# A change to a kernel

A Trainium2 kernel in raw Bass. Each change is traced through the code before it is run; then its result is given, and at the end why.

## The inputs

From the reference program:

~~~python
D_MODEL = 1024
BATCH = 1
SEQ = 512
DEPTH = 1
MIX_WIDTH = D_MODEL
MOBA_WIDTH = MIX_WIDTH // 2
MOBA_HEAD_DIM = 64
MOBA_HEADS = MOBA_WIDTH // MOBA_HEAD_DIM
MOBA_BLOCK = 256
MOBA_TOPK = 3
QUERY_CHUNK = 128
GDN_WIDTH = MIX_WIDTH - MOBA_WIDTH
GDN_HEAD_DIM = 128
GDN_HEADS = GDN_WIDTH // GDN_HEAD_DIM
GDN_CONV = 4
GDN_CHUNK = 64
IN_SPLITS = (MOBA_WIDTH,) * 4 + (GDN_WIDTH,) * 4 + (GDN_HEADS, GDN_HEADS)
IN_WIDTH = sum(IN_SPLITS)
RMS_EPS = 1e-6
NEG_INF = -1e30
A_HEADS = 4
A_DK = 128
A_DV = 128
A_CHUNK = 64
A_QK_W = A_HEADS * A_DK
A_V_W = A_HEADS * A_DV
B_HEADS = 8
B_KV_GROUPS = 2
B_HPG = B_HEADS // B_KV_GROUPS
B_HEAD_DIM = 64
B_Q_W = B_HEADS * B_HEAD_DIM
B_KV_W = B_KV_GROUPS * B_HEAD_DIM
CMP_LEN = 32
CMP_STRIDE = 16
CMP_HIDDEN = 256
SEL_LEN = 64
SEL_TOPK = 16
WINDOW = 512
Q_BLOCK = 128
FORCE_SCORE = 1e4
NEG = -1e30
ROPE_THETA = 500000.0
ROT_DIM = B_HEAD_DIM // 4
D_FF = 4 * D_MODEL
EPS = 1e-6
N_IN = int(sum(IN_SIZES))
def setup_inputs(seed=0):
    out = dict(first_inputs(seed))
    for name, value in second_inputs(seed + 1).items():
        if name != "x":
            out[name + "_2"] = value
    return out
def setup_inputs(seed=0):
    import zlib
    import numpy as np
    out = dict(_drawn_inputs(seed))
    spreads = {}
    factors = {'norm1_g_2': 5.4,
     'lb_param_2': 2.814,
     'hgrn_norm_g_2': 8.0,
     'cmp_pe_k_2': 8.0,
     'cmp_pe_v_2': 38.128,
     'cmp_w1_k_2': 2.87,
     'cmp_w2_k_2': 2.875,
     'norm2_g_2': 14.184,
     'final_g_2': 7.791}
    for name, (base, spread) in spreads.items():
        noise = np.random.default_rng([zlib.crc32(name.encode()), seed]).standard_normal(out[name].shape)
        drawn = base * np.exp(spread * noise) if base else spread * noise
        out[name] = __import__('jax').numpy.asarray(drawn.astype(out[name].dtype))
    for name, factor in factors.items():
        out[name] = (out[name] * factor).astype(out[name].dtype)
    return out
~~~

## The kernel

This version passes the check below. Parts that the changes do not touch are left out, as marked.

~~~python
from contextlib import ExitStack
import numpy as np
import concourse.bass as bass
from concourse import mybir
F32 = mybir.dt.float32
F32R = mybir.dt.float32r
I32 = mybir.dt.int32
ALU = mybir.AluOpType
ACT = mybir.ActivationFunctionType
AX = mybir.AxisListType.X
P = 128
T = 512
NT = T // P
D = 1024
KD = D // P
NC = 512
# ... lines 17 to 49 left out
SLAB_O1 = SLAB_Q1 + Q1_SLABS
SLAB_B2 = SLAB_O1 + O1_SLABS
SLAB_AI = SLAB_B2 + B2_SLABS
# ... lines 53 to 110 left out
def slab_units(w):
    k, n = w.shape
    w = np.pad(w, ((0, 0), (0, NC - n))) if n < NC else w
    return w.reshape(k // (2 * P), 2, P, NC).transpose(0, 2, 1, 3).reshape(-1, P, 2 * NC)
def by_partition(v):
    return v.reshape(-1, P).T
def two_blocks(nc, units, consts, params, x, w_ba, norm_post, final_g, positions, pe_kv, w1_kv, w2_kv, out):
# ... lines 118 to 122 left out
    with ctx:
# ... lines 124 to 130 left out
        raw = sb("w_raw", [P, RING, 2, NC], F32, 16)
        w_hi = sb("w_hi", [P, PARTS, 2, NC], F32R, 32)
        w_lo = sb("w_lo", [P, PARTS, 2, NC], F32R, 40)
# ... lines 134 to 144 left out
        PA = sb("token_major", [P, 3, NT, NC], F32, 136)
# ... lines 146 to 176 left out
        mixed = sb("mixed", [P, NT, D], F32, 96)
        post_w = sb("norm_post_sb", [P, D], F32, 196)
        acc = [nc.alloc_psum_tensor(f"acc{b}", [P, NC], F32) for b in range(4)]
        aux = [nc.alloc_psum_tensor(f"aux{b}", [P, NC], F32) for b in range(4)]
# ... lines 181 to 190 left out
        acc_out = [sem(f"acc_out{b}") for b in range(4)]
        dve = sem("dve_step")
        flipped = sem("flipped")
        flip_hi = sem("flip_hi")
        flip_lo = sem("flip_lo")
# ... lines 196 to 219 left out
        def weight_piece(pe, unit, j, b, k0, hi, lo, slab, first, last, tokens_out, halves=(0, 1)):
# ... lines 221 to 225 left out
            for kk in halves:
                k = k0 + kk
                cols = slice(b * P, (b + 1) * P)
                if tokens_out:
                    w = (w_hi[:, slot, kk], w_lo[:, slot, kk])
                    a = (hi[:, k, cols], lo[:, k, cols])
                    done = split_product(pe, acc[b][:], a, w, first and kk == 0, last and kk == 1)
                else:
                    w = (w_hi[:, slot, kk, cols], w_lo[:, slot, kk, cols])
                    a = (hi[:, k], lo[:, k])
                    done = split_product(pe, acc[b][:], w, a, first and kk == 0, last and kk == 1)
# ... lines 237 to 250 left out
            def fill(n):
                end = min(at[0] + int(2 * n), 8 * units)
                while at[0] < end:
                    p, half = divmod(at[0], 2)
                    j, b = divmod(p, 4)
                    halves = (0, 1) if half == 0 and at[0] + 2 <= end else (half,)
                    weight_piece(pe, unit + j, j, b, 2 * j, hi, lo, slab, j == 0, j == units - 1, tokens_out, halves)
                    at[0] += len(halves)
# ... lines 259 to 264 left out
        def flip_chunk(pe, source, k, n):
            if n >= 4:
                pe.wait_ge(flip_lo, n - 3)
# ... lines 268 to 276 left out
        def weight_unit(pe, unit, j, hi, lo, slab, tokens_out, count):
            pe.wait_ge(flip_lo, count + 2 * j + 2)
            for b in range(4):
                weight_piece(pe, unit + j, j, b, 2 * j, hi, lo, slab, j == 0, j == UPS - 1, tokens_out)
        def opening_slab(pe, unit, slab, tokens_out, count, chunk_ready, rows):
# ... lines 282 to 284 left out
            pe.wait_ge(flip_lo, count + 2)
# ... lines 286 to 292 left out
            pe.wait_ge(flip_lo, count + KD)
# ... lines 294 to 301 left out
        def flip_lo_chunk(eng, hi, lo, k, count, weight):
            eng.wait_ge(flip_hi, count + k + 1)
            nc.vector.scalar_tensor_tensor(out=lo[:, k], in0=aux[k % 4][:], scalar=weight(k),
                                           in1=hi[:, k].bitcast(F32), op0=ALU.mult,
                                           op1=ALU.subtract).then_inc(flip_lo, 1)
# ... lines 307 to 310 left out
        FLIP2 = FLIP_MIXED + KD
        FLIP_A, FLIP_B = FLIP2 + KD, FLIP2 + KD + 4
# ... lines 313 to 322 left out
        def rstd_diagonal(step):
            for t in range(NT):
                done = nc.vector.tensor_scalar(diag[:, t * P:(t + 1) * P], ident, rstd[:, t:t + 1], None, ALU.mult)
# ... lines 326 to 335 left out
        ss, rstd, tmp4 = small(0, 4), small(4, 4), small(8, 4)
# ... lines 337 to 341 left out
        half_ss, eps_col, deviation = small(340, 8), small(365, 1), small(366, 4)
# ... lines 343 to 352 left out
        STEPS = H1 * NT
# ... lines 354 to 359 left out
        def attention_on_tensor(pe, first, steps, B, score, values, fill, opening=lambda n: None):
# ... lines 361 to 416 left out
        def attention_on_vector(eng, first, steps, B, step, stage, parts, opened, bias, gate, result, beside):
# ... lines 418 to 433 left out
            def finish(n):
                m = n % 16
                eng.wait_ge(probs, first + n + 1)
                step(nc.vector.reciprocal(rs8[:, m:m + 1], psum_[:, m:m + 1]))
# ... lines 438 to 458 left out
        names = ("x_squares ba_split ba_product ba_row_out ba_flipped ba_tanh ba_in ba_exps "
# ... lines 460 to 462 left out
                 "o_ready o_out o_square z_silu mixed_squares post_done go_done ").split()
        on = {n: sem(n) for n in names}
# ... lines 465 to 476 left out
        moba_banks = Banks([aux[0], acc[0], aux[1], acc[1]], [aux[2], acc[2]], [aux[3], acc[3]], pr1, pt1)
        PB2 = sb("feature_major_2", [P, 16, T], F32, 96)
        PA2 = sb("token_major_2", [P, 3, NT, NC], F32, 128)
# ... lines 480 to 519 left out
        sq4 = sb("half_squares", [P, NC], F32, 196)
# ... lines 521 to 546 left out
        def hgrn_head_on_tensor(pe, h, fill):
            KD, KT, QL, KL = (HB[f"{n}{h % 2}"] for n in ("KD", "KT", "QL", "KL"))
# ... lines 549 to 590 left out
        BRANCH_STEPS = 2 * STEPS
# ... lines 592 to 594 left out
        def branches_on_tensor(pe, fill):
            scores_to, flips_to, values_to = [aux[0], aux[1]], aux[2], aux[3]
            def scores(n):
                if n >= BRANCH_STEPS:
                    return
                branch, k, g, t, h = branch_step(n)
                if n % 8 == 0:
                    pe.wait_ge(q_staged, SELECTED // 8 + n // 8 + 1)
                if n >= 2:
                    pe.wait_ge(biased, SELECTED + n - 1)
                w = (t + 1) * P
                q = q_st2[h][:, k % 2, t * P:(t + 1) * P]
                nc.tensor.matmul(scores_to[h][:, :w], q, ks2[:, branch, g, :w], start=True, stop=False)
                nc.tensor.matmul(scores_to[h][:, :w], q, kt2[:, branch, g, :w], start=False,
                                 stop=True).then_inc(scored, 1)
            def flip(n):
                branch, k, g, t, h = branch_step(n)
                pe.wait_ge(values_used, SELECTED + n + 2)
                if n:
                    pe.wait_ge(probs_out, SELECTED + n)
                for j in range(t + 1):
                    done = nc.tensor.transpose(flips_to[:, j * P:(j + 1) * P], pr2[:, h, j * P:(j + 1) * P], ident)
                done.then_inc(probs_flipped, 1)
            def weigh(pair):
                branch, k, g, t, h = branch_step(2 * pair)
                pe.wait_ge(probs_out, SELECTED + 2 * pair + 2)
                pe.wait_ge(values_used, SELECTED + 2 * pair + 3)
                a = branch * P + g * DH
                for j in range(t + 1):
                    for h in range(2):
                        done = nc.tensor.matmul(values_to[h * DH:(h + 1) * DH, 0:P], VSW[:, j, a:a + DH],
                                                pt2[:, h, j * P:(j + 1) * P], start=j == 0, stop=j == t)
                done.then_inc(weighed, 1)
            scores(0)
            for n in range(BRANCH_STEPS):
                scores(n + 1)
                fill(n)
                if n and n % 2 == 0:
                    weigh(n // 2 - 1)
                flip(n)
            weigh(BRANCH_STEPS // 2 - 1)
        def branches_on_scalar(act, beside):
            def move(n):
                branch, k, g, t, h = branch_step(n)
                w = (t + 1) * P
                act.wait_ge(probs_flipped, SELECTED + n + 1)
                nc.scalar.activation(pt2[:, h, :w], aux[2][:, :w], ACT.Copy).then_inc(probs_out, 1)
            for n in range(BRANCH_STEPS + 1):
                if n < BRANCH_STEPS:
                    branch, k, g, t, h = branch_step(n)
                    w, m = (t + 1) * P, n % 16
                    act.wait_ge(biased, SELECTED + n + 1)
                    if n >= 16:
                        act.wait_ge(values_used, SELECTED + n - 16 + 2)
                    nc.scalar.activation(pr2[:, h, :w], pr2[:, h, :w], ACT.Exp, scale=-1.0, bias=nmin[:, m:m + 1],
                                         accum_out=psum_[:, m:m + 1]).then_inc(probs, 1)
                if n:
                    move(n - 1)
                beside(n)
        def branches_on_vector(eng, step, stage, bias, gate, beside):
            def negate(n):
                branch, k, g, t, h = branch_step(n)
                w, m = (t + 1) * P, n % 16
                eng.wait_ge(scored, SELECTED + n + 2)
                if n >= 2:
                    eng.wait_ge(probs_flipped, SELECTED + n - 1)
                alone(eng)
                nc.vector.tensor_tensor_reduce(
                    out=pr2[:, h, :w], in0=aux[h][:, :w], in1=bias[:, T - w:], scale=1.0, scalar=3.0e38,
                    op0=ALU.add, op1=ALU.min, accum_out=nmin[:, m:m + 1]).then_inc(biased, 1)
            def scale_probs(n):
                branch, k, g, t, h = branch_step(n)
                w, m = (t + 1) * P, n % 16
                eng.wait_ge(probs, SELECTED + n + 1)
                step(nc.vector.reciprocal(rs8[:, m:m + 1], psum_[:, m:m + 1]))
                nc.vector.tensor_scalar(pr2[:, h, :w], pr2[:, h, :w], rs8[:, m:m + 1], gate(branch, 2 * k + h, t),
                                        ALU.mult, ALU.mult).then_inc(values_used, 1)
            def add_values(pair):
                branch, k, g, t, h = branch_step(2 * pair)
                y = YT[:, k, t * P:(t + 1) * P]
                eng.wait_ge(weighed, SELECTED + pair + 1)
                done = nc.vector.tensor_tensor(y, y, aux[3][:, 0:P], ALU.add)
# ... lines 677 to 682 stand in the diff
                        done = stage(n // 8 + 1, n % 8 - 1)
                        if n % 8 < 4:
# ... lines 685 to 692 stand in the diff
        def pe_second(pe):
            pe.wait_ge(flip_hi, FLIP2 - 2)
            pe.wait_ge(flip_lo, FLIP2 - 2)
            for t in range(NT):
                pe.wait_ge(on["post_done"], t + 1)
                for k in range(2):
                    done = nc.tensor.transpose(aux[k][:, t * P:(t + 1) * P], residual_chunk(t, k), ident)
# ... lines 700 to 707 stand in the diff
            fill(2)
            pe.wait_ge(on["post_done"], 3 * NT)
            flip_chunk(pe, residual_chunk, 4, FLIP2 + 4)
            flip_chunk(pe, residual_chunk, 5, FLIP2 + 5)
            pe.wait_ge(flip_lo, FLIP2 + 4)
            for k in (6, 7):
                fill(1)
                flip_chunk(pe, residual_chunk, k, FLIP2 + k)
            fill(2)
            pe.wait_ge(flip_lo, FLIP2 + 6)
            fill(4)
            pe.wait_ge(flip_lo, FLIP2 + 8)
            fill(1)
            pe.wait_ge(diag_ready, 2)
            nc.tensor.matmul(aux[0][:], const("ones"), diag[:], start=True, stop=True).then_inc(row_summed, 1)
            fill(3)
            weight_slab(pe, U_B2 + UPS, ht_hi, ht_lo, SLAB_B2 + 1, False)
            weight_slab(pe, U_AI, ht_hi, ht_lo, SLAB_AI, True)
            for b in range(4):
                pe.wait_ge(acc_out[b], SLAB_Q2)
            for h in range(HG):
                hgrn_head_on_tensor(pe, h, slab_in_pieces(pe, h * UPS + U_Q2, ht_hi, ht_lo, h + SLAB_Q2, h >= 2))
            fill = slab_in_pieces(pe, U_GATE, ht_hi, ht_lo, SLAB_GATE, False)
            fill(1)
            pe.wait_ge(on["rot_used"], N_ROPED)
            rotate(pe, aux[0], ROPED[-1])
            fill(12)
            def hidden_products(kv):
                for ab in range(2):
                    pe.wait_ge(w1_in[ab], 16 * (kv + 1))
                    for lp in range(8):
                        for hh in range(2):
                            done = nc.tensor.matmul(hid_bank[kv][hid_rows[hh], 0:P],
                                                    xc[:, kv, ab, lp].rearrange("p g c -> p (g c)")
                                                    [:, ab:ab + 2 * CMP_C - 1],
                                                    w1[:, ab, lp, hh * P:(hh + 1) * P],
                                                    start=ab == 0 and lp == 0, stop=ab == 1 and lp == 7)
                    done.then_inc(w1_used, 1)
            def hidden_flip(kv):
                pe.wait_ge(on["hid_out"], 2 * kv + 1)
                nc.tensor.transpose(hid_bank[kv][:, P:2 * P], hraw[kv][:], ident).then_inc(w1_used, 1)
            pe.wait_ge(on["cmp_blocks"], 1)
            hidden_products(0)
            fill(1)
            hidden_flip(0)
            fill(2)
            pe.wait_ge(on["ya_ready"], 1)
            pe.wait_ge(on["hid_out"], 2)
            flip_on_tensor(pe, lambda t, k: AG[:, t, k * P:(k + 1) * P], 4, FLIP_A)
            pe.wait_ge(on["cmp_blocks"], 2)
            pe.wait_ge(on["rot_used"], N_ROPED + 1)
            pe.wait_ge(flip_lo, FLIP_A + 2)
            hidden_products(1)
            pe.wait_ge(flip_lo, FLIP_A + 3)
            pe.wait_ge(w2_in, 16)
            for hh in range(2):
                done = nc.tensor.matmul(aux[2][:, 0:2 * CMP_C], w2[:, 0, hh], hid[:, 0, hh], start=hh == 0,
                                        stop=hh == 1)
            done.then_inc(on["cmp_kv"], 1)
            gates = [slab_in_pieces(pe, U_GATE + UPS * n, ht_hi, ht_lo, SLAB_GATE + n, False)
                     for n in range(1, GATE_SLABS)]
            gates[0](1)
            hidden_flip(1)
            pe.wait_ge(flip_lo, FLIP_A + 4)
            pe.wait_ge(on["cmp_z"], 1)
            for t in range(NT):
                for c in range(4):
                    if t == 2 and c == 0:
                        pe.wait_ge(on["hid_out"], 4)
                    o = aux[t // 2][:].rearrange("p (t g c k) -> p t c g k", t=2, g=2, c=4)[:, t % 2, c]
                    done = nc.tensor.matmul(o, PB2[:, 8 + c, t * P:(t + 1) * P], kcz[:], start=True, stop=True)
                if t % 2:
                    done.then_inc(on["c_scores"], 1)
            pe.wait_ge(on["hid4_ready"], 1)
            for g in range(2):
                for hh in range(2):
# ... lines 784 to 815 left out
            with pe.Fori(0, 2) as s:
                weight_slab(pe, s * 2 + (U_BR + 4), yb_hi, yb_lo, s + (SLAB_BR + 2), False, units=2,
                            operand=(flip_lo, FLIP_B))
# ... lines 819 to 872 left out
        def act_second(act):
            act.dma_start(pos[:], positions).then_inc(pos_in, 16)
            flip_hi_part(act, ht_hi, 4, FLIP2, lambda k: param("norm1", k))
            act.wait_ge(on["post_done"], 12)
            for t in range(NT):
                nc.scalar.activation(xn[:, t], X[:, t], ACT.Square,
                                     accum_out=ss[:, t:t + 1]).then_inc(on["x2_squares"], 1)
                if t == 1:
                    flip_hi_part(act, ht_hi, 6, FLIP2, lambda k: param("norm1", k), first=4)
                if t == 2:
                    flip_hi_part(act, ht_hi, 7, FLIP2, lambda k: param("norm1", k), first=6)
            flip_hi_part(act, ht_hi, KD, FLIP2, lambda k: param("norm1", k), first=7)
            act.wait_ge(on["x2_squares"], NT)
            nc.scalar.activation(deviation, ss, ACT.Sqrt, scale=1.0 / D,
# ... lines 887 to 899 left out
            for b in range(4):
                wait_bank(act, b, SLAB_AI, U_AI + UPS - 1)
                nc.scalar.activation(VH[:, b], acc[b][:], ACT.Copy, scale=rstd[:, b:b + 1]).then_inc(acc_out[b], 1)
# ... lines 903 to 909 left out
            for h in range(HG):
# ... lines 911 to 913 left out
                for b in range(4):
                    wait_bank(act, b, h + SLAB_Q2, h * UPS + (U_Q2 + UPS - 1))
                    if h >= 2:
                        nc.scalar.activation(PA2[:, h - 1, b], acc[b][:], ACT.Copy,
                                             scale=rstd[:, b:b + 1]).then_inc(acc_out[b], 1)
                    else:
                        nc.scalar.activation(PB2[:, h * 4 + (8 + b)], acc[b][:], ACT.Copy).then_inc(acc_out[b], 1)
# ... lines 921 to 934 left out
            nc.scalar.activation(small(364, 1), rstd[:, 0:1], ACT.Gelu_apprx_tanh, scale=0.0)
# ... lines 936 to 998 left out
            with act.Fori(0, FF_HALVES) as f:
                with act.Fori(0, FF1_SLABS) as i:
                    for b in range(4):
                        act.wait_ge(on["fflo_s"], f * 16 + i * 4 + 1)
                        wait_bank(act, b, f * SLABS_HALF + i + SLAB_FF, f * U_HALF + i * UPS + (U_FF + UPS - 1))
                        nc.scalar.activation(ff_r[:, b], acc[b][:], ACT.Relu).then_inc(acc_out[b], 1)
# ... lines 1005 to 1008 left out
            nc.scalar.activation(small(364, 1), rstd[:, 0:1], ACT.Sqrt, scale=0.0)
            def squares_of_half(n, t):
                act.wait_ge(acc_out[t], SLAB_END - 1 + n)
                nc.scalar.activation(sq4[:], X[:, t, n * NC:(n + 1) * NC], ACT.Square,
                                     accum_out=half_ss[:, 4 * n + t:4 * n + t + 1]).then_inc(on["x4_squares"], 1)
                act.wait_ge(on["x4_squares"], n * (NT + t) + t + 1)
            def first_half_scaled(t):
                act.wait_ge(on["last_scale"], t + 1)
                nc.scalar.activation(xn[:, t, 0:NC], xn[:, t, 0:NC], ACT.Copy,
# ... lines 1018 to 1020 left out
            for t in range(NT):
                squares_of_half(1, t)
                nc.scalar.activation(deviation[:, t:t + 1], half_ss[:, 4 + t:5 + t], ACT.Sqrt, scale=1.0 / D,
# ... lines 1024 to 1028 left out
        def dve_second(eng, step):
            V = nc.vector
            def mean_root(squares):
                eng.wait_ge(squares, NT)
                step(V.tensor_scalar(ss, ss, 1.0 / D, EPS, ALU.mult, ALU.add))
                rsqrt(step, ss, rstd, tmp4)
# ... lines 1035 to 1054 left out
            for k in range(2, KD):
                flip_lo_chunk(eng, ht_hi, ht_lo, k, FLIP2, lambda k: param("norm1", k))
            eng.wait_ge(on["x2_squares"], NT + 1)
            step(V.reciprocal(rstd, deviation))
            rstd_diagonal(step)
            rstd_row(eng, 1)
            def feature_slab_out(i):
                for b in range(4):
                    wait_bank(eng, b, i + SLAB_B2, i * UPS + (U_B2 + UPS - 1))
                    V.tensor_tensor(PB2[:, i * 4 + b], acc[b][:], R[:], ALU.mult).then_inc(acc_out[b], 1)
# ... lines 1065 to 1087 left out
            def hgrn_gates_on_vector(h):
                B, E, KD, KT, QL, KL = HB["B"], HB["E"], *(HB[f"{n}{h % 2}"] for n in ("KD", "KT", "QL", "KL"))
# ... lines 1090 to 1192 left out
            def scale_gate(n, b, gate, at):
                wait_bank(eng, b, SLAB_GATE + n, U_GATE + UPS * n + UPS - 1)
                V.tensor_tensor(gate[:, at + b], acc[b][:], R[:], ALU.mult).then_inc(acc_out[b], 1)
# ... lines 1196 to 1238 left out
            for a in range(2):
# ... lines 1240 to 1244 left out
                step(V.reciprocal(sm16, sm16))
# ... lines 1246 to 1262 left out
            def branch_a_out(s, b):
# ... lines 1264 to 1267 left out
                V.scalar_tensor_tensor(out=chunk, in0=chunk, scalar=1.0, in1=acc[b][:], op0=ALU.add,
# ... lines 1269 to 1280 left out
            def low_part(k):
                eng.wait_ge(flip_hi, FLIP_B + k + 1)
                V.tensor_tensor(yb_lo[:, k], YT[:, k], yb_hi[:, k].bitcast(F32), ALU.subtract).then_inc(flip_lo, 1)
# ... lines 1284 to 1296 left out
            with eng.Fori(0, 2) as s:
                for b in range(4):
                    both = gate_b[:, s * 4 + b]
                    wait_bank(eng, b, s + (SLAB_BR + 2), s * 2 + (U_BR + 5))
                    V.scalar_tensor_tensor(out=TM[:, b % 2], in0=both, scalar=1.0, in1=acc[b][:], op0=ALU.add,
# ... lines 1302 to 1307 left out
            def add_to_residual(slab, last_unit, n, scale=None):
                for b in range(4):
                    wait_bank(eng, b, slab, last_unit)
                    cols = X[:, b, n * NC:(n + 1) * NC] if isinstance(n, int) else X[:, b, bass.ts(n, NC)]
                    if scale is None:
                        V.tensor_tensor(cols, cols, acc[b][:], ALU.add).then_inc(acc_out[b], 1)
                    else:
                        V.scalar_tensor_tensor(out=cols, in0=acc[b][:], scalar=scale[:, b:b + 1], in1=cols,
# ... lines 1316 to 1321 left out
            step(V.tensor_tensor(ff_scale, rstd, rstd, ALU.mult))
# ... lines 1323 to 1337 left out
            for t in range(NT):
                eng.wait_ge(acc_out[t], SLAB_END - 1)
                step(V.tensor_tensor(xn[:, t, 0:NC], X[:, t, 0:NC], fin_w[:, 0:NC], ALU.mult))
            new = slice(NC, D)
            def add_half(t):
                wait_bank(eng, t, SLAB_END - 1, N_UNITS - 1)
                V.scalar_tensor_tensor(out=X[:, t, new], in0=acc[t][:], scalar=ff_scale[:, t:t + 1], in1=X[:, t, new],
                                       op0=ALU.mult, op1=ALU.add).then_inc(acc_out[t], 1)
            def scaled(t):
                eng.wait_ge(on["x4_squares"], NT + 2 * t + 2)
                V.reciprocal(last_y[t], deviation[:, t:t + 1]).then_inc(on["last_scale"], 1)
# ... lines 1349 to 1356 left out
            V.tensor_scalar(xn[:, NT - 1, 0:NC], xn[:, NT - 1, 0:NC], last_y[NT - 1], None,
# ... lines 1358 to 1406 left out
        def _(pool):
            def split(unit, i, j, reused, pieces):
# ... lines 1409 to 1417 left out
                else:
                    for kk in range(2):
                        for first in (0, NC // 2):
                            cols = slice(first, first + NC // 2)
# ... lines 1422 to 1536 left out
        def _(pe):
# ... lines 1538 to 1581 left out
            def last_tile_output(n):
                if n == 0:
                    new_values_on_tensor(pe, NT - 1)
                    pe.wait_ge(acc_out[0], SLAB_O1)
                if n == 1:
                    output_on_tensor(pe, NT - 1, aux[3]).then_inc(on["o_ready"], 1)
                    for b in range(1, 4):
                        pe.wait_ge(acc_out[b], SLAB_O1)
# ... lines 1590 to 1593 left out
                pair, g = n // 8, n // NT % 2
                if n == 0:
                    pe.wait_ge(first_turned, 32)
                if n == 8:
                    pe.wait_ge(others_turned, 3 * 32)
                q = q_st1[pair % 2][:, g, tokens]
                nc.tensor.matmul(bank, q, ks1[:, key_slot[pair], g, :w], start=True, stop=False)
                return nc.tensor.matmul(bank, q, kt1[:, pair, g, :w], start=False, stop=True)
            attention_on_tensor(pe, MOBA, STEPS, moba_banks, moba_score,
                                lambda n, j: V1[:, j, n // NT * DH:(n // NT + 1) * DH], output_read,
                                last_tile_output)
            pe.wait_ge(on["go_done"], NT)
            pe.wait_ge(values_used, MOBA + STEPS + 1)
            flip_on_tensor(pe, lambda t, k: PA[:, 1 + k // 4, t, (k % 4) * P:(k % 4 + 1) * P], KD, FLIP_MIXED)
            with pe.Fori(0, O1_SLABS) as i:
                weight_slab(pe, i * UPS + U_O1, ht_hi, ht_lo, i + SLAB_O1, True, operand=(flip_lo, FLIP_MIXED))
            pe_second(pe)
        def delta_tile_on_scalar(act, n, beside_root, beside_level=lambda m: None, beside_values=lambda: None):
            act.wait_ge(on["row_sums"], n + 1)
            nc.scalar.activation(G["EG"][:], aux[0][:], ACT.Exp).then_inc(on["e_ready"], 1)
            act.wait_ge(on["dec_in"], n + 1)
            nc.scalar.activation(G["DEC"][:], G["DEC"][:], ACT.Exp).then_inc(on["dec_ready"], 1)
            beside_root()
            act.wait_ge(on["t0"], n + 1)
            nc.scalar.activation(G["TB"][:], as_blocks(aux[0]), ACT.Copy).then_inc(on["t0_out"], 1)
            for m in range(6):
                rows = slice(0, P) if m < 5 else blocks[1]
                act.wait_ge(on["x_ready"], n * 6 + m + 1)
                nc.scalar.activation(G["XS"][rows], as_blocks(aux[1], rows), ACT.Copy).then_inc(on["x_out"], 1)
                beside_level(m)
            act.wait_ge(on["wt_ready"], n + 1)
            nc.scalar.activation(G["WN"][:], aux[0][:], ACT.Copy, scale=-1.0).then_inc(on["wn_out"], 1)
            beside_level(6)
            beside_values()
            act.wait_ge(on["vn_ready"], n + 1)
            nc.scalar.activation(G["VN"][:], aux[1][:], ACT.Copy).then_inc(on["vn_out"], 1)
        @block.scalar
        def _(act):
            for count in (*acc_out, on["conv_silu"]):
                act.sem_inc(count, 1)
            act.dma_start(C[:, 0:P], consts[:, 0:P]).then_inc(ident_in, 16)
            act.dma_start(PAR[:], params).then_inc(params_in, 16)
            act.wait_ge(params_in, 16)
            flip_hi_part(act, ht_hi, 4, FLIP1, lambda k: param("norm_pre", k))
            for q in range(4):
                act.wait_ge(x_in[q], 16)
            for t in range(NT):
                nc.scalar.activation(xn[:, t], X[:, t], ACT.Square,
                                     accum_out=ss[:, t:t + 1]).then_inc(on["x_squares"], 1)
            flip_hi_part(act, ht_hi, KD, FLIP1, lambda k: param("norm_pre", k), first=4)
            def convolved(c, b):
                act.wait_ge(on["conv_done"], c + 1)
                alone(act)
                nc.scalar.activation(PB[:, c], conv4[:, b], ACT.Silu).then_inc(on["conv_silu"], 1)
            def tokens_of(n):
                act.wait_ge(on["g_flip"], n + 1)
                if 4 <= n < 8:
                    act.wait_ge(on["g_reduced"], n - 2)
                if n < 4:
                    nc.scalar.activation(sq[:, n], aux[n % 2][:], ACT.Square).then_inc(on["g_copy"], 1)
                elif n < 8:
                    nc.scalar.activation(sq[:, n - 4], aux[n % 2][:], ACT.Square).then_inc(on["g_square"], 1)
                    nc.scalar.activation(KM[:, n - 4], aux[n % 2][:], ACT.Copy).then_inc(on["g_copy"], 1)
                else:
                    nc.scalar.activation(VM[:, n - 8], aux[n % 2][:], ACT.Copy).then_inc(on["g_copy"], 1)
            with act.Fori(0, D1_SLABS - 1) as i:
                for b in range(4):
                    convolved(i * 4 + b, b)
            tokens_of(0)
            tokens_of(1)
            convolved(8, 0)
            tokens_of(2)
            tokens_of(3)
            convolved(9, 1)
            convolved(10, 2)
            act.wait_ge(on["ba_product"], 1)
            nc.scalar.activation(ba_row[0:8], aux[2][0:8, :], ACT.Copy).then_inc(on["ba_row_out"], 1)
# ... lines 1671 to 1676 stand in the diff
            nc.scalar.activation(nega, param("a_log", 0, HG), ACT.Exp).then_inc(on["ba_tanh"], 1)
# ... lines 1678 to 1684 stand in the diff
            nc.scalar.activation(egl, aux[2][:, 16:32], ACT.Exp).then_inc(on["gate_exps"], 1)
            tokens_of(10)
            tokens_of(11)
            act.wait_ge(on["gate_done"], 1)
            nc.scalar.activation(dl, dl, ACT.Exp).then_inc(on["gate_exps"], 1)
            for b in range(4):
                wait_bank(act, b, SLAB_DZ, U_DZ + UPS - 1)
                nc.scalar.activation(DZ[:, b], acc[b][:], ACT.Copy, scale=rstd[:, b:b + 1]).then_inc(acc_out[b], 1)
            def gate_of_output():
                for b in range(4):
                    act.wait_ge(acc_out[b], SLAB_Q1)
                nc.scalar.activation(DZ, DZ, ACT.Silu).then_inc(on["z_silu"], 1)
            def alibi_beside(m):
                if m == 0:
                    nc.scalar.activation(alibi[0][:], const("alibi"), ACT.Copy)
                if m == 6:
                    nc.scalar.activation(alibi[1][:], const("alibi"), ACT.Copy, scale=0.5)
            def tile_on_scalar(n, by_token):
                delta_tile_on_scalar(act, n, lambda: None)
                for b in range(4):
                    wait_bank(act, b, n + SLAB_Q1, n * UPS + (U_Q1 + UPS - 1))
                    if by_token:
                        nc.scalar.activation(PA[:, n + -2, b], acc[b][:], ACT.Copy,
                                             scale=rstd[:, b:b + 1]).then_inc(acc_out[b], 1)
                    else:
                        nc.scalar.activation(PB[:, n * 4 + (12 + b)], acc[b][:], ACT.Copy).then_inc(acc_out[b], 1)
            def last_tile_on_scalar(n):
                def gated():
                    for b in range(4):
                        wait_bank(act, b, n + SLAB_Q1, n * UPS + (U_Q1 + UPS - 1))
                        nc.scalar.activation(Z1[:, b], acc[b][:], ACT.Silu,
                                             scale=rstd[:, b:b + 1]).then_inc(acc_out[b], 1)
                    nc.scalar.activation(small(364, 1), rstd[:, 0:1], ACT.Exp, scale=0.0)
                delta_tile_on_scalar(act, n, gate_of_output, alibi_beside, gated)
            def squares_of_tile(n):
                act.wait_ge(on["o_out"], n + 2)
                nc.scalar.activation(G["AT"][:], GO[:, n], ACT.Square).then_inc(on["o_square"], 1)
            for by_token in (False, True):
                with act.Fori(2 * by_token, 3 if by_token else 2) as n:
                    tile_on_scalar(n, by_token)
                    squares_of_tile(n)
            last_tile_on_scalar(NT - 1)
            def square_last_output(n):
                if n == 2:
                    act.wait_ge(on["o_out"], NT + 1)
                    nc.scalar.activation(G["KBG"][:], GO[:, NT - 1], ACT.Square).then_inc(on["o_square"], 1)
                    act.dma_start(post_w[:], norm_post).then_inc(post_in, 16)
            attention_on_scalar(act, MOBA, STEPS, moba_banks, square_last_output)
            flip_hi_part(act, ht_hi, KD, FLIP_MIXED, lambda k: param("gdn_norm") if k >= 4 else 1.0)
            nc.scalar.activation(small(364, 1), rstd[:, 0:1], ACT.Sqrt, scale=0.0)
            for n in range(O1_SLABS):
                for b in range(4):
                    wait_bank(act, b, n + SLAB_O1, n * UPS + (U_O1 + UPS - 1))
                    nc.scalar.activation(xn[:, b, n * NC:(n + 1) * NC], acc[b][:], ACT.Square,
                                         accum_out=half_ss[:, 4 * n + b:4 * n + b + 1])\
                        .then_inc(on["mixed_squares"], 1)
                    if n:
                        act.wait_ge(acc_out[3], SLAB_O1 + 1)
                        act.wait_ge(on["mixed_squares"], 4 + 2 * b + 1)
                        nc.scalar.activation(deviation[:, b:b + 1], half_ss[:, 4 + b:5 + b], ACT.Sqrt, scale=1.0 / D,
                                             bias=half_ss[:, b:b + 1]).then_inc(on["mixed_squares"], 1)
            act_second(act)
        @block.vector
        def _(eng):
            step = Steps(eng, dve)
            for count in (values_used, on["g_reduced"], on["o_out"], on["rot_used"], on["h_summed"],
                          on["mt_lo_s"], on["fflo_s"]):
                eng.sem_inc(count, 1)
            V = nc.vector
            def row_norm(squares, n, width):
                step(V.tensor_scalar(ss, ss, 1.0 / width, EPS, ALU.mult, ALU.add))
                rsqrt(step, ss, rstd, tmp4)
            eng.wait_ge(params_in, 16)
            for k in range(4):
                flip_lo_chunk(eng, ht_hi, ht_lo, k, FLIP1, lambda k: param("norm_pre", k))
            eng.wait_ge(on["x_squares"], NT)
# ... lines 1761 to 1775 left out
            def projected(i):
                for b in range(4):
                    wait_bank(eng, b, i + SLAB_D1, i * UPS + (U_D1 + UPS - 1))
                    V.tensor_tensor(PB[:, i * 4 + b], acc[b][:], R[:], ALU.mult).then_inc(acc_out[b], 1)
# ... lines 1780 to 1813 left out
            step(V.tensor_tensor(bv, aux[3][:, 0:32].rearrange("p (t c) -> p t c", c=8),
                                 rstd.unsqueeze(2).to_broadcast([P, NT, 8]), ALU.mult))
# ... lines 1816 to 1915 left out
                step(V.tensor_tensor(G["S"][:], G["S"][:], spread(egl[:, four], DG), ALU.mult))
                step(V.tensor_tensor(G["S"][:], G["S"][:], as_heads(aux[3]), ALU.add))
# ... lines 1918 to 1930 left out
                    rest = V.tensor_tensor(ks1[own_rows[1 - g], key_slot[m], g], PB[own_rows[g], 16 + m],
                                           ks1[own_rows[g], key_slot[m], g].bitcast(F32), ALU.subtract)
                    if g == 0:
                        step(rest)
                rest.then_inc(on["k_split_1"], 1)
            def moba_stage(pair, part):
                q, both = PB[:, 12 + pair], q_st1[pair % 2]
                if part == 0:
                    return V.scalar_tensor_tensor(out=q, in0=q, scalar=-DH ** -0.5, in1=R[:],
                                                  op0=ALU.mult, op1=ALU.mult)
                g = (part - 1) % 2
                own, other = own_rows[g], own_rows[1 - g]
                if part < 3:
                    return V.tensor_copy(both[own, g], q[own])
                return V.tensor_tensor(both[other, g], q[own], both[own, g].bitcast(F32), ALU.subtract)
            for n in step.loop(NT - 2, 20):
                delta_tile_on_vector(n, lambda m: None, lambda n: prepare_tile(n + 1), False)
            def first_keys(n):
                prepare_tile(n + 1)
                for b in range(4):
                    eng.wait_ge(acc_out[b], SLAB_Q1 + 2)
                round_keys(0)
                rest_of_keys(0)
                round_keys(1)
            def beside_last(m):
                if m == 0:
                    rest_of_keys(1)
                if m == 1:
                    eng.wait_ge(on["k_split_1"], 2)
                    for part in range(3):
                        step(moba_stage(0, part))
                if m == 2:
                    step(moba_stage(0, 3))
                if m == 3:
                    moba_stage(0, 4).then_inc(q_staged, 1)
            def last_keys(n):
                for pair in (2, 3):
                    round_keys(pair)
                    rest_of_keys(pair)
                eng.wait_ge(on["k_split_1"], 4)
            delta_tile_on_vector(NT - 2, lambda m: None, first_keys, False)
            delta_tile_on_vector(NT - 1, beside_last, last_keys, True)
            eng.wait_ge(on["x_out"], 6 * NT - 4)
            def moba_bias(n):
                head = n // NT
                if head >= 2 and n % NT == 0:
                    eng.wait_ge(alibi_scaled, head - 1)
                return alibi[head % 2]
            def beside(n):
                four = slice((NT - 1) * HG, NT * HG)
                if n == 1:
                    eng.wait_ge(on["o_ready"], NT)
                    V.tensor_tensor(GO[:, NT - 1], as_heads(aux[3]), spread(c_rq[:, four], DG),
                                    ALU.mult).then_inc(on["o_out"], 1)
                if n == 4:
                    squares_summed(NT - 1, four, G["KBG"])
                if n == 3:
                    eng.wait_ge(on["vn_out"], NT)
                    for b in range(4):
                        eng.wait_ge(acc_out[b], SLAB_O1)
                if n == 5:
                    step(V.tensor_scalar(go_ss, go_ss, 1.0 / DG, EPS, ALU.mult, ALU.add))
                    rsqrt(step, go_ss, go_rs, t32[:, 0:16])
                    eng.sem_inc(on["go_rs_ready"], 1)
            attention_on_vector(eng, MOBA, STEPS, moba_banks, step, moba_stage, 5, 5, moba_bias, None,
                                lambda n: Z1[:, n % NT, n // NT * DH:(n // NT + 1) * DH], beside)
            flip_lo_part(eng, ht_hi, ht_lo, KD, FLIP_MIXED, lambda k: param("gdn_norm") if k >= 4 else 1.0)
            eng.wait_ge(post_in, 16)
            step(V.memset(eps_col, EPS))
            for b in range(4):
                eng.wait_ge(on["mixed_squares"], b + 1)
                if b == 3:
                    step(V.tensor_scalar(half_ss[:, 0:4], half_ss[:, 0:4], 1.0 / D, EPS, ALU.mult, ALU.add))
                V.tensor_tensor(mixed[:, b, 0:NC], acc[b][:], post_w[:, 0:NC], ALU.mult).then_inc(acc_out[b], 1)
            def residual_part(t, first, last):
                V.scalar_tensor_tensor(out=X[:, t, first:last], in0=mixed[:, t, first:last], scalar=rstd[:, t:t + 1],
# ... lines 2007 to 2022 stand in the diff
def kernel(**inputs):
    import concourse.bacc as bacc
    from concourse.bass_utils import run_bass_kernel_spmd
    a = {k: np.asarray(v) for k, v in inputs.items()}
    w, w2 = a["w_in"][0], a["w_in_2"][0]
    q2 = w2[:, 2048:2560].reshape(D, 2, 4, DH).transpose(0, 2, 1, 3).reshape(D, NC)
    kv = w2[:, 2560:3328]
    gate = w2[:, 3352:5400]
    at = lambda m, *starts: [m[:, c:c + NC] for c in starts]
    slabs = at(w, 2048, 2560, 3072, 3584, 0, 512, 1024, 1536)
    slabs += at(a["w_out"][0], 0, NC)
    slabs += at(w2, 0, 512, 1024)
    slabs += [q2, np.concatenate([kv[:, 0:128], kv[:, 256:384], kv[:, 512:640], kv[:, 128:256]], axis=1),
              w2[:, 1536:2048],
              np.concatenate([kv[:, 384:512], kv[:, 640:768], w2[:, 3328:3352]], axis=1)]
    slabs += at(gate, 0, NC, D, D + NC)
    slabs += at(a["w_br_a_2"][0], 0, NC) + at(a["w_br_b_2"][0], 0, NC)
    slabs += [a["w_out_2"][0][:, n:n + NC] for n in (0, NC)]
    for f in range(FF_HALVES):
        half = slice(f * FF // 2, (f + 1) * FF // 2)
        slabs += [a["w_ff1_2"][0][:, half][:, i * NC:(i + 1) * NC] for i in range(FF1_SLABS)]
        slabs += [a["w_ff2_2"][0][half, n:n + NC] for n in (0, NC)]
    params = np.zeros((P, N_PARAM), np.float32)
    def put(name, value):
        p, q = PARAM_COLS[name]
        params[:, p:q] = value
    put("norm_pre", by_partition(a["norm_pre_w"][0]))
    put("norm1", by_partition(a["norm1_g_2"][0]))
    put("norm2", by_partition(a["norm2_g_2"][0]))
    put("conv", a["conv_w"][0].reshape(4, 12, P).transpose(2, 1, 0).reshape(P, 48))
    put("gdn_norm", a["gdn_norm_w"][0][:, None])
    put("hgrn_norm", a["hgrn_norm_g_2"][0][:, None])
    put("lb", np.concatenate([by_partition(a["lb_param_2"][0]), by_partition(a["lb_param_2"][1])], axis=1))
    put("a_log", a["a_log"][0][None, :])
    put("dt_bias", a["dt_bias"][0][None, :])
    pe = np.stack([a["cmp_pe_k_2"][0], a["cmp_pe_v_2"][0]]).reshape(2, 16, P).transpose(2, 0, 1)
    w1 = np.stack([a["cmp_w1_k_2"][0], a["cmp_w1_v_2"][0]]).reshape(2, 2, 8, P, 256).transpose(0, 1, 3, 2, 4)
    w2c = np.stack([a["cmp_w2_k_2"][0], a["cmp_w2_v_2"][0]]).reshape(2, 2, P, DH).transpose(2, 0, 1, 3)
    arrays = {
        "units": np.concatenate([slab_units(s) for s in slabs]),
        "consts": constant_table(),
        "params": params,
        "x": a["x"][0],
        "w_ba": w[:, 4096:4104].reshape(KD, P, 8).transpose(1, 0, 2).reshape(P, 8 * KD),
        "norm_post": np.broadcast_to(a["norm_post_w"][0], (P, D)),
        "final_g": np.broadcast_to(a["final_g_2"], (P, D)),
        "positions": np.broadcast_to(a["positions_2"][0], (P, T)),
        "pe_kv": pe.reshape(P, 32),
        "w1_kv": w1.reshape(2, 2, P, 8 * 256),
        "w2_kv": np.concatenate([w2c, w2c], axis=3).reshape(P, 4 * P),
    }
    arrays = {k: np.ascontiguousarray(v) for k, v in arrays.items()}
    nc = bacc.Bacc("TRN2", target_bir_lowering=False, num_devices=1)
    aps = {k: nc.dram_tensor(k, v.shape, mybir.dt.from_np(v.dtype), kind="ExternalInput").ap()
           for k, v in arrays.items()}
    result = nc.dram_tensor("result", (T, D), F32, kind="ExternalOutput").ap()
    two_blocks(nc, out=result, **aps)
    r = run_bass_kernel_spmd(nc, [arrays], core_ids=[0])
    return r.results[0]["result"].reshape(1, T, D)
~~~

## The check

Each version is built for the chip and then run in the instruction-level simulator with its race detector on. The run must end, and the outputs must be finite and agree with the reference within bounds. A version can fail by a data race, a semaphore race, a deadlock, NaN or inf, wrong values, a read of memory that it has not written, or a refusal by the build. The simulator fills memory that was never written with NaN and refuses most reads of bytes that still belong to an earlier tile.

## Change 1, to the kernel above

~~~diff
--- before.py
+++ after.py
@@ -677,6 +677,8 @@
                 if branch and t == NT - 1:
                     done.then_inc(on["y_summed"], 1)
             for n in range(BRANCH_STEPS + 2):
+                if 1 <= n <= BRANCH_STEPS:
+                    scale_probs(n - 1)
                 if n < BRANCH_STEPS:
                     negate(n)
                     if 1 <= n % 8 < 5 and n < BRANCH_STEPS - 8:
@@ -685,8 +687,6 @@
                             step(done)
                         else:
                             done.then_inc(q_staged, 1)
-                if 1 <= n <= BRANCH_STEPS:
-                    scale_probs(n - 1)
                 if n >= 3 and n % 2:
                     add_values((n - 3) // 2)
                 beside(n)
@@ -700,8 +700,9 @@
                     if t == NT - 1:
                         done.then_inc(flipped, 1)
             fill = slab_in_pieces(pe, U_B2, ht_hi, ht_lo, SLAB_B2, False)
-            pe.wait_ge(flip_lo, FLIP2 + 2)
-            fill(2)
+            for k in range(2):
+                pe.wait_ge(flip_lo, FLIP2 + k + 1)
+                fill(1)
             pe.wait_ge(on["post_done"], 2 * NT)
             flip_chunk(pe, residual_chunk, 2, FLIP2 + 2)
             flip_chunk(pe, residual_chunk, 3, FLIP2 + 3)
@@ -1671,6 +1672,7 @@
             tokens_of(4)
             convolved(11, 3)
             tokens_of(5)
+            tokens_of(6)
             act.wait_ge(on["ba_in"], 1)
             bv = ba.rearrange("p (t c) -> p t c", c=8)
             nc.scalar.activation(heads(beta), bv[:, :, 0:4], ACT.Tanh, scale=0.5).then_inc(on["ba_tanh"], 1)
@@ -1678,7 +1680,7 @@
             nc.scalar.activation(t32[:, 0:16], t32[:, 0:16], ACT.Exp, scale=-1.0).then_inc(on["ba_exps"], 1)
             act.wait_ge(on["ba_exps"], 1)
             nc.scalar.activation(t32[:, 16:32], t32[:, 0:16], ACT.Ln, bias=1.0).then_inc(on["sp_log"], 1)
-            for n in range(6, 10):
+            for n in range(7, 10):
                 tokens_of(n)
             act.wait_ge(on["gate_cols"], 1)
             nc.scalar.activation(eg, aux[2][:, 0:16], ACT.Exp).then_inc(on["gate_exps"], 1)
@@ -2007,16 +2009,16 @@
                                        in1=X[:, t, first:last], op0=ALU.mult,
                                        op1=ALU.add).then_inc(on["post_done"], 1)
             for t in range(NT):
-                eng.wait_ge(on["mixed_squares"], 4 + 2 * t + 1)
-                step(V.tensor_tensor(mixed[:, t, NC:], acc[t][:], post_w[:, NC:], ALU.mult))
                 eng.wait_ge(on["mixed_squares"], 4 + 2 * t + 2)
-                V.reciprocal(rstd[:, t:t + 1], deviation[:, t:t + 1]).then_inc(acc_out[t], 1)
-                eng.wait_ge(acc_out[t], SLAB_B2)
+                step(V.reciprocal(rstd[:, t:t + 1], deviation[:, t:t + 1]))
+                eng.wait_ge(acc_out[t], SLAB_O1 + 1)
                 residual_part(t, 0, 256)
+                V.tensor_tensor(mixed[:, t, NC:], acc[t][:], post_w[:, NC:], ALU.mult).then_inc(acc_out[t], 1)
             for k in range(2):
                 flip_lo_chunk(eng, ht_hi, ht_lo, k, FLIP2, lambda k: param("norm1", k))
             for first, last in ((256, 512), (512, 1024)):
                 for t in range(NT):
+                    eng.wait_ge(acc_out[t], SLAB_B2)
                     residual_part(t, first, last)
             eng.wait_ge(on["post_done"], 12)
             dve_second(eng, step)
~~~

### Trace

1. Hunks in order.
- `branches_on_vector`: `scale_probs(n - 1)` moves ahead of `negate(n)`. It touches `pr2`, `psum_`, `rs8`, `probs`, `biased`, `values_used`; indirectly `aux[0..1]`, `aux[3]`.
- `pe_second`: one wait on `flip_lo` for `FLIP2 + 2` plus `fill(2)` becomes two rounds, waits for `FLIP2 + 1` and `FLIP2 + 2`, each followed by `fill(1)`. It touches `ht_hi`, `ht_lo`, `acc[0]`, `acc[1]`.
- Scalar: `tokens_of(6)` moves ahead of the wait on `ba_in`; the later loop starts at 7. It touches `aux[0]`, `sq[:, 2]`, `KM[:, 2]`, `g_flip`, `g_reduced`.
- Vector tail: reciprocal, first residual quarter and second-half product are reordered. It touches `rstd`, `mixed`, `acc[t]`, `acc_out[t]`, `post_done`; the wait for `SLAB_B2` moves into the later loops.

2. Hunk one, can the new order stall? Vector trip n=0 runs `negate(0)`. Trip 1 runs `scale_probs(0)`, waiting for `probs` at SELECTED+1. That comes from the scalar Exp(0), which needs only `biased` at SELECTED+1, given by `negate(0)`. Then `negate(1)` runs. At a middle trip n=10, `scale_probs(9)` needs Exp(9), which needs `negate(9)` and `values_used` for step -7 (not asked, n<16). `negate(10)` needs `probs_flipped` at SELECTED+9, which is flip(8), needing `scale_probs(8)` and move(7), both from earlier trips. At n = BRANCH_STEPS only the scale runs, and the last trip has neither. No printed wait for Exp(n-1) reaches back to `negate(n)`, and `scale_probs(n - 1)` stays between `beside(n - 1)` and `beside(n)`. No cycle.

3. Hunk one, is any buffer crossed? `negate(n)` writes the head half of `pr2` last used by step n-2, held by `probs_flipped`; `scale_probs(n-1)` works on the other head. For `aux[3]`: weigh(pair) overwrites the bank after `values_used` reaches SELECTED+2·pair+3, which with the initial increment is `scale_probs(2·pair+1)`, in vector trip 2·pair+2. `add_values(pair - 1)` reads the bank in trip 2·pair+1, so it is earlier in the queue, with a stepped reciprocal between. The Trainium skill's PSUM page calls the VectorE queue strict FIFO. The separation that `negate` used to add is gone, but the queue position and the stepped reciprocal still stand between. The content of `alone` is left out.

4. Hunk two. What does one `fill(1)` issue? `end = min(at[0] + int(2 * n), 8 * units)` gives end = 2 with at[0] = 0. Then `p, half = divmod(0, 2)` is (0, 0), `j, b` is (0, 0), and `halves = (0, 1) if half == 0 and at[0] + 2 <= end` picks both halves. So `weight_piece` gets k0 = 0, halves (0, 1).

5. Inside `weight_piece`, `for kk in halves: k = k0 + kk` visits k=0 and k=1. With `tokens_out` False, `a = (hi[:, k], lo[:, k])`, so the first piece reads `ht_hi[:, 0]`, `ht_lo[:, 0]`, `ht_hi[:, 1]`, `ht_lo[:, 1]`. The split in units of 1 is over the bank b, not over the contraction chunk. The second `fill(1)` is j=0, b=1 and also reads both chunks.

6. What has been awaited at the first `fill(1)`? `pe.wait_ge(flip_lo, FLIP2 + k + 1)` with k=0 is FLIP2+1. Vector raises it with `flip_lo_chunk(..., 0, FLIP2, ...)`, whose own wait is `flip_hi` at FLIP2+1. Chunk 1 is written by the next vector call, after `flip_hi` reaches FLIP2+2, and raises `flip_lo` to FLIP2+2. Hence at FLIP2+1 the write of `ht_lo[:, 1]` is not finished and may not be started; the scalar write of `ht_hi[:, 1]` is not implied either.

7. Could something else order the pair? The earlier waits in `pe_second` are `flip_hi` and `flip_lo` at FLIP2-2 and `post_done` up to NT, all before the new chunks. Lines 221 to 225 of `weight_piece` are left out; its arguments are unit, slab and bank, with no flip count, so a wait on weights and on `acc_out[b]` is what they could hold. For bank 0 `acc_out[0]` reaches SLAB_B2 with the vector product in the t=0 trip, which is before both low chunks, so it gives nothing about chunk 1. The next waits agree with two chunks per j: the j=1 pieces come after `flip_lo` at FLIP2+4. The tensor engine therefore reads `ht_hi[:, 1]` and `ht_lo[:, 1]` while scalar and vector write them, with no edge. The engines are independent streams joined only by semaphores.

8. Hunk three, could it stall earlier? `tokens_of(6)` waits for `g_flip` at 7 and `g_reduced` at 4. `convolved(11, 3)` is already issued, so its inputs exist, and its bank `aux[0]` was released by `tokens_of(4)`. Whether the vector engine reaches the third reduction before needing `ba_tanh` lies in lines 1780 to 1813 and beyond, which are left out. `sq[:, 2]` was written by `tokens_of(2)`; 4 on `g_reduced` with its initial 1 means three reductions, covering index 2. Data is covered; a cycle stays undecided, since the order is unseen.

9. Hunk four. `eng.wait_ge(on["mixed_squares"], 4 + 2 * t + 2)` covers both the square read of `acc[t]` and the root into `deviation`. The reciprocal is stepped before `residual_part(t, 0, 256)`. `acc_out[t]` at SLAB_O1+1 marks the first-half product into `mixed[:, t, 0:NC]`. The second product then raises it to SLAB_B2 = SLAB_O1+2, one increment as before. The later loops wait for SLAB_B2 ahead of reading columns 512 to 1024. The bank is released only after its last read. Sound.

10. Weighing: the pass-like places are hunks one and four. Hunk three has an unseen chance of a cycle. Hunk two has an unordered read and write of chunk 1 in the printed lines, on every run as far as ordering goes. The forecast is a data race on `ht_lo[:, 1]` / `ht_hi[:, 1]`, with a deadlock from the early `tokens_of(6)` as the lesser alternative.

Verdict before the run: it fails with a data race (chance of passing: 4 in 100).

### Result

The version failed with a data race.

~~~text
RaceCondition: Single-core race (core 0)
READ(ht_hi_58) without proper synchronization with prior op WRITE(ht_hi_58) which is Activation instruction #211, but this READ is only synchronized with Activation instructions through #210.
Prior Instruction I-7112 : ACT Activation wait:S[flipped]>=18 out=[dt.float32r@ht_hi_58_set+512:[[4096, 128], [1, 512]]] in=[dt.float32@aux1_set:[[512, 128], [1, 512]], 0, dt.float32@params_sb_52_set+9:[[90, 128], [1, 1]], 0] func=ActivationFunctionType.Copy  update:S[flip_hi]++1
Current Instruction I-2939 :  PE Matmult out=[dt.float32@acc0_set:[[512, 128], [1, 512]]] in=[dt.float32r@ht_hi_58_set+512:[[4096, 128], [1, 512]], dt.float32r@w_hi_55_set+512:[[2048, 128], [1, 128]]] start_tensor_calc=False stop_tensor_calc=False tile_size=(128, 128) tile_position=(0, 0) 
~~~

## Trying a fix

Steps 5 to 7 found this: offset 512 is chunk 1 of `ht_hi`, `start_tensor_calc=False` marks the second half, and ACT #211 waits for `flipped` at 18, FLIP2+2. After FLIP2+1 only half 0 of bank 0 may issue; a fractional `fill` supplies that split.

~~~diff
--- before.py
+++ after.py
@@ -703,5 +703,5 @@
             for k in range(2):
                 pe.wait_ge(flip_lo, FLIP2 + k + 1)
-                fill(1)
+                fill(k + 0.5)
             pe.wait_ge(on["post_done"], 2 * NT)
             flip_chunk(pe, residual_chunk, 2, FLIP2 + 2)
~~~

With k=0, `int(2 * 0.5)` gives one half, which reads chunk 0 alone; with k=1, three halves finish bank 0 and do all of bank 1 after FLIP2+2. The total stays at four halves, so later fills keep their places. The risk is how the left-out ends of `weight_piece` treat a single half, though `fill` plainly provides for one. A second fault in the other hunks could still show, but their printed waits hold. Chance of passing: 83 in 100.

The patched version passed the check.

The pass confirms that the half-piece split orders the chunk 1 reads and that the left-out ends of `weight_piece` accept a single half; the patched version was not run on a chip. It cures the fault and keeps the early start, for one half. "only half 0 of bank 0 may issue" holds for the order in which `fill` issues; by the data, FLIP2+1 covers half 0 of every j=0 bank, since with `tokens_out` False it reads chunk 0 alone. That 18 is FLIP2+2 and that `start_tensor_calc=False` marks the second half rest on left-out lines (the value of `FLIP_MIXED`, the body of `split_product`); offset 512 in `ht_hi` and in `w_hi` gives chunk 1 and half 1 without them.

## Why change 1 failed

A read of what another engine writes must follow a wait that implies the end of that write; the code and the message give this rule. Before the change, one wait for FLIP2 + 2 stood ahead of both pieces. It implied both low writes and, through their `flip_hi` waits, both high writes. A chip would be exposed too: the Trainium skill's overview page says engines run in parallel and synchronize only through semaphores, so stale chunk 1 values could be multiplied (not run).

The trace in hindsight. Steps 4 to 7 decided it and hold. Step 7 rested partly on lines 221 to 225, which are left out; the message settles that nothing there orders the `ht_hi` pair. Step 8 left open whether the early `tokens_of(6)` could deadlock, its vector side being unprinted. The patched version keeps that move and passes, so in the simulator it does not. Step 3 left `alone` unseen, and the same pass shows that the checker accepts the order of hunk one; neither says anything about a chip.

To carry over. When one wait before several pieces is split into a rising wait per piece, work out which operand chunks each piece reads, since a piece counted by output bank may need more than one chunk of the contraction at once.
